# A change to a kernel

A Trainium2 kernel in Tile for eight cores. Each change is traced through the code before it is run; then its result is given, and at the end why.

## The inputs

From the reference program:

~~~python
D_MODEL = 1024
BATCH = 1
SEQ = 2048
DEPTH = 1
CHUNK = 64
PLE_DIM = 256
CONV_WIDTH = D_MODEL // 2
CONV_GROUPS = 8
CONV_K = 3
RWKV_WIDTH = D_MODEL - CONV_WIDTH
RWKV_HEAD = 64
RWKV_HEADS = RWKV_WIDTH // RWKV_HEAD
DECAY_LORA = 64
AICL_LORA = 64
GATE_LORA = 128
D_FF = 2816
FFN_CONV_K = 3
NORM_EPS = 1e-6
GN_EPS = 64e-5
RWKV_COLS = 3 * RWKV_WIDTH + DECAY_LORA + AICL_LORA + GATE_LORA
IN_COLS = 3 * CONV_WIDTH + RWKV_COLS
kernel_name = "hymba_shortconv_rwkv7_convffn_ple"
_drawn_inputs = setup_float32
def setup_float32(seed: int = 0) -> dict:
    key = jax.random.key(0)
    ks = jax.random.split(key, 32)
    n = lambda k, shape, scale: jax.random.normal(k, shape, jnp.float32) * scale
    gain = lambda k, shape: 1.0 + 0.02 * jax.random.normal(k, shape, jnp.float32)
    L = DEPTH
    return {
        "x": n(ks[0], (BATCH, SEQ, D_MODEL), 1.0),
        "p": n(ks[1], (DEPTH, BATCH, SEQ, PLE_DIM), 1.0),
        "mix_norm_g": gain(ks[2], (L, D_MODEL)),
        "w_in": n(ks[3], (L, D_MODEL, IN_COLS), D_MODEL ** -0.5),
        "conv_mix_w": n(ks[4], (L, CONV_K, CONV_WIDTH), CONV_K ** -0.5),
        "rwkv_mu": jax.random.uniform(ks[5], (L, RWKV_COLS), jnp.float32),
        "rwkv_w0": jax.random.uniform(ks[6], (L, RWKV_WIDTH), jnp.float32, -4.0, 1.0),
        "rwkv_w_up": n(ks[7], (L, DECAY_LORA, RWKV_WIDTH), 0.1 * DECAY_LORA ** -0.5),
        "rwkv_a0": n(ks[8], (L, RWKV_WIDTH), 0.5),
        "rwkv_a_up": n(ks[9], (L, AICL_LORA, RWKV_WIDTH), 0.5 * AICL_LORA ** -0.5),
        "rwkv_g_up": n(ks[10], (L, GATE_LORA, RWKV_WIDTH), GATE_LORA ** -0.5),
        "rwkv_k_k": 0.85 + n(ks[11], (L, RWKV_WIDTH), 0.05),
        "rwkv_k_a": 1.0 + n(ks[12], (L, RWKV_WIDTH), 0.05),
        "rwkv_r_k": n(ks[13], (L, RWKV_HEADS, RWKV_HEAD), 0.1),
        "rwkv_gn_w": gain(ks[14], (L, RWKV_WIDTH)),
        "rwkv_gn_b": n(ks[15], (L, RWKV_WIDTH), 0.02),
        "w_out": n(ks[16], (L, D_MODEL, D_MODEL), D_MODEL ** -0.5),
        "ffn_norm_g": gain(ks[17], (L, D_MODEL)),
        "ffn_w_up": n(ks[18], (L, D_MODEL, 2 * D_FF), D_MODEL ** -0.5),
        "ffn_conv_w": n(ks[19], (L, FFN_CONV_K, 2 * D_FF), FFN_CONV_K ** -0.5),
        "ffn_conv_b": n(ks[20], (L, 2 * D_FF), 0.02),
        "ffn_w_down": n(ks[21], (L, D_FF, D_MODEL), D_FF ** -0.5),
        "ple_w_proj": n(ks[22], (L, PLE_DIM, D_MODEL), PLE_DIM ** -0.5),
        "ple_norm_g": gain(ks[23], (L, D_MODEL)),
        "ple_gate_norm_g": gain(ks[24], (L, D_MODEL)),
        "ple_w_gate": n(ks[25], (L, D_MODEL, D_MODEL), D_MODEL ** -0.5),
        "final_norm_g": gain(ks[26], (D_MODEL,)),
    }
def setup_float32(seed=0):
    import zlib
    import numpy as np
    out = dict(_drawn_inputs(seed))
    spreads = {}
    factors = {'rwkv_w_up': 8.0,
     'rwkv_k_k': 7.025,
     'rwkv_k_a': 3.366,
     'rwkv_gn_w': 8.0,
     'rwkv_gn_b': 8.0,
     'ffn_norm_g': 4.933,
     'ffn_conv_b': 4.942,
     'ple_norm_g': 64.0,
     'ple_gate_norm_g': 64.0,
     'final_norm_g': 7.856}
    for name, (base, spread) in spreads.items():
        noise = np.random.default_rng([zlib.crc32(name.encode()), seed]).standard_normal(out[name].shape)
        drawn = base * np.exp(spread * noise) if base else spread * noise
        out[name] = __import__('jax').numpy.asarray(drawn.astype(out[name].dtype))
    for name, factor in factors.items():
        out[name] = (out[name] * factor).astype(out[name].dtype)
    return out
def setup_inputs():
    return {k: jnp.asarray(v).astype(jnp.bfloat16) for k, v in setup_float32(0).items()}
~~~

## The kernel

This version passes the check below. Parts that the changes do not touch are left out, as marked.

~~~python
import numpy as np
import concourse.bass as bass
import concourse.tile as tile
from concourse import mybir
from concourse.libnrt import ArmIdentity
from concourse.kernels.custom_comms.operand import get_peer_info
F32 = mybir.dt.float32
F16 = mybir.dt.float16
BF = mybir.dt.bfloat16
AF = mybir.ActivationFunctionType
OP = mybir.AluOpType
KAP = 0.5 * float(np.exp(-0.5))
# ... lines 13 to 17 left out
def _consts():
    i = np.arange(128)
    ident = (i[:, None] == i[None, :]).astype(np.float32)
# ... lines 21 to 28 left out
    cen = ident - blk / 64.0
# ... lines 30 to 36 left out
    return np.concatenate([ident, mask, blk, cen, sel0, sel1, ii, low, mlow, sel0 + sel1, cums, 0 * blk + 1, pair], 1).astype(np.float16)
# ... lines 38 to 48 left out
def kernel(tc, ins, outs):
    nc = tc.nc
    V, S, G, PE, SY = nc.vector, nc.scalar, nc.gpsimd, nc.tensor, nc.sync
# ... lines 52 to 55 left out
    pid_v = V.partition_id()
    grp = [list(range(8))]
# ... lines 58 to 60 left out
    psum = tc.alloc_tile_pool(name="ps", bufs=4, space=bass.MemoryType.PSUM)
    psum2 = tc.alloc_tile_pool(name="ps2", bufs=2, space=bass.MemoryType.PSUM)
    psum3 = tc.alloc_tile_pool(name="ps3", bufs=2, space=bass.MemoryType.PSUM)
# ... lines 64 to 67 left out
    def pc2(dt=F32):
        return psum2.tile([128, 512 if dt == F32 else 1024], dt, name="pc", tag="pc")
# ... lines 70 to 72 left out
    rpool = tc.alloc_tile_pool(name="rwkv", bufs=1)
# ... lines 74 to 78 left out
    S.activation(warm[:], nh[:], AF.Sqrt, scale=0.0, bias=epsc[:, 0:1])
    def warm_act(func, dep):
        n = dep.shape[0]
        S.activation(warm[0:n, 0:1], dep, func, scale=0.0, bias=one[0:n, :])
    one = cpool.tile([128, 1], F32, name="one")
# ... lines 84 to 87 left out
    def busy(n):
        for _ in range(n):
            PE.matmul(pz[:, 0:256], lhsT=zw[:, 0:128], rhs=zw[:], start=True, stop=True)
    busy(29)
    g_mix = rpool.tile([128, 1024], BF, name="g_mix", tag="Kb")
    S.dma_start(out=g_mix[:], in_=ins["mix_norm_g"][0, :].partition_broadcast(128))
# ... lines 94 to 97 left out
    for tt in range(2):
        SY.dma_start(out=xt[:, tt, :], in_=x_in[0, bass.ds(row0 + tt * 128, 128), :])
    roff = SY.snap((pid * 256 + 2046) % 2048)
    SY.dma_start(out=xh[:], in_=x_in[0, bass.ds(roff, 2), :].rearrange("r (k f) -> (r k) f", k=8), cond=pid > 0, bounds_check="skip_entire_dma")
    cst = cpool.tile([128, cdat.shape[1]], F16, name="cst")
    S.dma_start(out=cst[:, 0:128], in_=cdram[:, 0:128])
    g16 = rpool.tile([16, 128], BF, name="g16", tag="g16")
    for i in range(2):
        S.dma_start(out=g16[8 * i:8 * i + 8, :], in_=ins["mix_norm_g"][0, :].rearrange("(k f) -> k f", k=8))
    ident = cst[:, 0:128]
# ... lines 108 to 110 left out
    sel = [cst[:, 640:768], cst[:, 768:896]]
# ... lines 112 to 122 left out
        (eng or S).dma_start(out=t[:], in_=ap.partition_broadcast(128))
# ... lines 124 to 153 left out
        t = (pool or wpool).tile([128, 2048], BF, name="w", tag="w")
        if after is not None:
            G.tensor_copy(t[0:2, 0:1], after[:, 0:1])
        v = t[:].rearrange("p (k c) -> p k c", k=kk)
        SY.dma_start(out=v, in_=src)
        return v
    w_in = ins["w_in"][0].rearrange("(ko p) c -> p ko c", p=128)
    def win(c0, n):
        return [wload(w_in[:, :, c0 + 256 * i:c0 + 256 * i + 256], 8) for i in range(n)]
    wl = win(3072, 1)
    SY.dma_start(out=cst[:, 128:], in_=cdram[:, 128:])
    SY.dma_start(out=wup[0:64, :], in_=ins["rwkv_w_up"][0])
    SY.dma_start(out=wup[64:65, :], in_=ins["rwkv_w0"][0:1, :])
    SY.dma_start(out=aup[64:128, :], in_=ins["rwkv_a_up"][0])
    wk = win(2048, 2)
    wr = win(1536, 2)
    wv = win(2560, 2)
    wc, wx, wb = [], [], []
    for i in range(2):
        wc += win(1024 + 256 * i, 1)
        wx += win(256 * i, 1)
        wb += win(512 + 256 * i, 1)
    wppv = wload(ins["ple_w_proj"][0].rearrange("(k p) c -> p k c", p=128), 2)
    w_o = ins["w_out"][0].rearrange("(ko p) c -> p ko c", p=128)
    wo = [wload(w_o[:, 2 * i:2 * i + 2, :], 2) for i in range(4)]
    w_u = ins["ffn_w_up"][0].rearrange("(ko p) c -> p ko c", p=128)
    junk = ppool.tile([128, 1024], BF, name="junk")
    def rstd_of(ss, n, tag):
        ms = ppool.tile([128, n], F32, name="ms_" + tag)
        V.tensor_scalar(ms[:], ss, 1.0 / 1024.0, EPS, OP.mult, OP.add)
        rs = ppool.tile([128, n], F32, name="rs_" + tag)
        G.tensor_tensor(rs[:], ms[:], nh[:, 0:n], OP.pow)
        return rs
    hT = rpool.tile([128, 8, 258], F16, name="hT")
    ss0 = ppool.tile([128, 4], F32, name="ss0")
    V.memset(ss0[:], 0.0)
    xg = rpool.tile([128, 2, 1024], F16, name="xg", tag="GM")
    xgh = rpool.tile([16, 128], F16, name="xgh", tag="AR")
    rms = rpool.tile([128, 3, 128], F16, name="rms", tag="PTa")
    b2 = rpool.tile([16, 2], F32, name="b2", tag="b2")
    b16 = rpool.tile([16, 16], F32, name="b16", tag="b16")
    prt = pc2(BF)
    identb = cpool.tile([128, 128], BF, name="identb")
    V.tensor_copy(identb[:], ident)
    def prow_T():
        PE.transpose(prt[:, 0:42], prow[:], identb[0:42, 0:42])
    ET = mybir.EngineType
    order0 = tc.manual_schedule(engines={ET.PE, ET.Activation, ET.DVE, ET.Pool})
    order0.__enter__()
    def square(tt, n, src):
        S.activation(junk[0:n, 0:src.shape[1]], src, AF.Square, scale=1.0 / 32.0, accum_out=ss0[0:n, tt:tt + 1])
    def root(tt, n, src):
        S.activation(ss0[0:n, tt:tt + 1], src, AF.Sqrt, bias=epsc[0:n, 0:1])
    def diag(tt, n):
        V.reciprocal(ss0[0:n, tt:tt + 1], ss0[0:n, tt:tt + 1])
        V.tensor_scalar_mul(rms[0:n, tt, 0:n], ident[0:n, 0:n], ss0[0:n, tt:tt + 1])
    tp = [[ps(), ps()] for _ in range(2)]
    def turned(tt):
        for k in range(8):
            PE.matmul(tp[tt][k // 4][:, (k % 4) * 128:(k % 4) * 128 + 128], lhsT=xg[:, tt, k * 128:(k + 1) * 128], rhs=rms[:, tt, :],
                      start=True, stop=True)
    def turned_out(tt, hh, eng):
        eng(hT[:, 4 * hh:4 * hh + 4, 2 + 128 * tt:130 + 128 * tt], tp[tt][hh][:].rearrange("p (k t) -> p k t", k=4))
    V.tensor_reduce(b2[:], ident[0:16, 0:16].rearrange("p (r k) -> p r k", r=2), mybir.AxisListType.X, OP.add)
    V.tensor_copy(b16[:].rearrange("p (r k) -> p r k", r=2), b2[:].rearrange("p (r o) -> p r o", o=1).broadcast_to([16, 2, 8]))
    for tt in range(2):
        V.tensor_tensor(xg[:, tt, :], xt[:, tt, :], g_mix[:], OP.mult)
        square(tt, 128, xt[:, tt, :])
        root(tt, 128, ss0[:, tt:tt + 1])
    square(2, 16, xh[:])
    diag(0, 128)
    V.tensor_tensor(xgh[:], xh[:], g16[:], OP.mult)
    turned(0)
# ... lines 227 to 233 stand in the diff
    busy(2)
    turned(1)
    diag(2, 16)
    busy(2)
    PE.matmul(ph[:, 16:32], lhsT=xgh[:], rhs=rms[0:16, 2, 0:16], start=True, stop=True)
# ... lines 239 to 245 stand in the diff
    bln = cpool.tile([128, 1], F32, name="bln")
    V.memset(bln[:], GN_EPS)
    par = cpool.tile([128, 64], F32, name="par")
    V.tensor_copy(par[:, 0:42], prt[:, 0:42])
    omu = cpool.tile([128, 14], F32, name="omu")
    V.tensor_scalar(omu[:], par[:, 0:14], -1.0, 1.0, OP.mult, OP.add)
    def pc(nm, i):
        return par[:, off[nm] + i:off[nm] + i + 1]
    hw0 = cpool.tile([128, 8], F32, name="hw0")
    V.tensor_scalar_mul(hw0[:], par[:, off["rwkv_w0"]:off["rwkv_w0"] + 8], 0.5)
    V.tensor_scalar_mul(hw0[:, 4:8], hw0[:, 4:8], -1.0)
    hka = cpool.tile([128, 8], F32, name="hka")
    V.tensor_scalar_mul(hka[:, 0:4], par[:, off["rwkv_k_a"]:off["rwkv_k_a"] + 4], -0.5)
    V.tensor_scalar(hka[:, 4:8], hka[:, 0:4], 1.0, None, OP.add)
    cfp = cpool.tile([128, 188], F32, name="cfp")
    cw, fpar = cfp[:, 0:12], cfp[:, 12:188]
    ASC = 1.0 / 64.0
    fv = fpar.rearrange("p (j n) -> p j n", n=44)
    blkr = rpool.tile([128, 4, 128], F16, name="blkr")
    def late_consts():
        fp = pcv(BF)
        PE.transpose(fp[:, 0:12], crow[:], identb[0:12, 0:12])
        for i in range(2):
            PE.transpose(fp[:, 12 + 88 * i:100 + 88 * i], frow[:, i, :], identb[0:88, 0:88])
        V.tensor_copy(cfp[:], fp[:, 0:188])
    def late_scale():
        V.tensor_scalar_mul(fv[:, :, 22:44], fv[:, :, 22:44], ASC)
        for j in range(4):
            V.tensor_scalar_mul(blkr[:, j, :], blk, pc("rk", j))
    order1 = tc.manual_schedule(engines={ET.PE, ET.Activation, ET.DVE, ET.Pool})
    order1.__enter__()
    def proj(w, n, pool=ps):
        p_ = pool()
        for ko in range(8):
            PE.matmul(p_[:, 0:258], lhsT=w[n // 2][:, ko, (n % 2) * 128:(n % 2) * 128 + 128], rhs=hT[:, ko, :], start=ko == 0, stop=ko == 7)
        return p_
    zs = rpool.tile([128, 14, 256], F16, name="zs")
    tmpz = tc.alloc_tile_pool(name="tmpz", bufs=3)
    dpool = tc.alloc_tile_pool(name="dtmp", bufs=2)
    def lerp(p_, m):
        t0 = tmpz.tile([128, 256], F16, name="t0")
        S.activation(t0[:], p_[:, 2:258], AF.Copy, scale=omu[:, m:m + 1])
        V.scalar_tensor_tensor(zs[:, m, :], p_[:, 1:257], par[:, m:m + 1], t0[:], OP.mult, OP.add)
    def v3(ap):
        return ap.rearrange("p (c t) -> p c t", c=4)
    tw = rpool.tile([128, 256], F16, name="tw", tag="tw")
    tg = rpool.tile([128, 256], F16, name="tg")
    sg = rpool.tile([128, 256], F16, name="sg")
    thw = rpool.tile([128, 2, 512], F16, name="thw", tag="Pa")
    tha = rpool.tile([128, 4, 256], F16, name="tha", tag="tha")
    kkr = rpool.tile([128, 4, 256], F16, name="kkr", tag="kkr")
    sq = rpool.tile([128, 4, 256], BF, name="sq", tag="ec")
    rc = rpool.tile([128, 16], F32, name="rc")
    rhi = rpool.tile([128, 16], BF, name="rhi")
    Tall = rpool.tile([128, 3, 8, 128], F16, name="Tall", tag="PTa")
    T = {}
    for c in (1, 2, 3):
        T[c] = Tall[:, c - 1, :, :]
        G.tensor_copy(T[c][64:128, :, :], low[64:128, :].rearrange("p (o t) -> p o t", o=1).broadcast_to([64, 8, 128]))
    k2 = rpool.tile([128, 4, 256], F16, name="k2")
    nb = rpool.tile([128, 4, 256], F16, name="nb", tag="nb")
    AR = rpool.tile([128, 2, 4, 256], BF, name="AR", tag="AR")
    Bh = rpool.tile([128, 4, 256], BF, name="Bh", tag="Bh")
    Kh = rpool.tile([128, 4, 256], BF, name="Kh", tag="Kh")
    Bb = rpool.tile([128, 4, 256], F16, name="Bb", tag="Bb")
    Kb = rpool.tile([128, 4, 256], F16, name="Kb", tag="Kb")
    bon = rpool.tile([128, 4, 256], F16, name="bon", tag="bon")
    dcol = rpool.tile([128, 4, 4], F32, name="dcol")
    yT = rpool.tile([128, 8, 256], F16, name="yT")
    scr = rpool.tile([128, 4608], F32, name="scr", tag="rcv")
    ep = scr[:, 0:1040].rearrange("p (j c t) -> p j c t", j=4, c=4)
    em = scr[:, 1040:2064].rearrange("p (j c t) -> p j c t", j=4, c=4)
    stg = scr[:, 2064:4112].rearrange("p (n u a t) -> p n u a t", n=8, u=2, a=2)
    V.memset(tw[64:128, :], 1.0)
    def cumsum(j):
        p_ = pc2()
# ... lines 322 to 333 left out
    def decay_in():
        for w in range(2):
            p_ = pc2()
# ... lines 337 to 339 left out
        p_ = pcv()
# ... lines 341 to 349 left out
        p_ = cumsum(j)
# ... lines 351 to 358 left out
    def prep_r(j):
        V.tensor_tensor(v3(AR[:, 0, j, :]), v3(kkr[:, j, :]), ep[:, j, :, 0:64], OP.mult)
        G.tensor_tensor(v3(AR[:, 1, j, :]), v3(zs[:, j, :]), ep[:, j, :, 1:65], OP.mult)
    def prep_b(j):
# ... lines 363 to 365 left out
        V.tensor_tensor(v3(Bh[:, j, :]), v3(nb[:, j, :]), em[:, j, :, :], OP.mult)
# ... lines 367 to 369 left out
    p_ = proj(wk, 0)
# ... lines 371 to 420 left out
        p_ = proj(wv, n, pcv if n == 3 else ps)
        S.activation(zs[:, 8 + n, :], p_[:, 2:258], AF.Copy, scale=omu[:, 8 + n:9 + n])
        S.activation(vsh[n][:], p_[:, 1:257], AF.Copy, scale=par[:, 8 + n:9 + n])
    def mix_v():
        for n in range(4):
            V.tensor_tensor(zs[:, 8 + n, :], zs[:, 8 + n, :], vsh[n][:], OP.add)
    later = []
    def conv_steps():
        for n in range(4):
            got = []
            for nm, w in (("cg", wc), ("cx", wx), ("cb", wb)):
                p_ = pcv()
                for ko in range(8):
                    PE.matmul(p_[:, 0:258], lhsT=w[n // 2][:, ko, (n % 2) * 128:(n % 2) * 128 + 128], rhs=hT[:, ko, :], start=ko == 0, stop=ko == 7)
                    if ko == 7:
                        t = dpool.tile([128, 258], F16, name=nm, bufs=3)
                        S.copy(t[:], p_[:, 0:258])
# ... lines 438 to 440 left out
            def finish(n=n, got=got):
# ... lines 442 to 446 left out
                for sh in (1, 0):
                    cs_ = dpool.tile([128, 256], F16, name="cs")
                    E.tensor_scalar_mul(cs_[:], cx[:, sh:sh + 256], cw[:, 4 * sh + n:4 * sh + n + 1])
                    E.tensor_tensor(cv[:], cv[:], cs_[:], OP.add)
# ... lines 451 to 454 left out
    def fill(n):
        for _ in range(n):
            if next(filler, 0) == 0:
                break
# ... lines 459 to 462 left out
    def ev(dst, src):
        cnt[0] += 1
        (S.copy if cnt[0] % 2 else V.tensor_copy)(dst, src)
    HALF = (((0, 0), (1, 1)), ((1, 0), (0, 1)))
    def pairs():
        for hp in HALF:
            for hd in range(8):
                for w, c in hp:
                    yield w, hd, c, slice(64 * c, 64 * c + 64)
# ... lines 472 to 478 left out
    PP = rpool.tile([128, 4, 16, 64], F16, name="PP", tag="PP")
    P = [PP[:, 0, :, :], PP[:, 1, :, :]]
    PT = [PP[:, 2, :, :], PP[:, 3, :, :]]
    TT = [rpool.tile([128, 16, 64], F16, name="TT%d" % i, tag="TT%d" % i) for i in range(2)]
    pl = [pc2(), pc2()]
    def m4(ap):
        return ap.rearrange("p (u a t) -> p u a t", u=1, a=1).broadcast_to([128, 2, 2, 64])
    def gram(jp, w):
        pe = [ps(), ps()]
        for c in range(2):
            sl = slice(64 * c, 64 * c + 64)
            tk = slice(128 * w + 64 * c, 128 * w + 64 * c + 64)
            for q in range(2):
                j = 2 * jp + q
                for e in range(2):
                    fs = slice(64 * e, 64 * e + 64)
                    PE.matmul(pe[e][sl, 256 * q:256 * q + 128], lhsT=Bh[fs, j, tk], rhs=AR[fs, :, j, tk], start=True, stop=True)
                for e in range(2):
                    fs = slice(64 * e, 64 * e + 64)
                    PE.matmul(pe[e][sl, 256 * q + 128:256 * q + 256], lhsT=Kh[fs, j, tk], rhs=AR[fs, :, j, tk], start=True, stop=True)
                for e in range(2):
                    fs = slice(64 * e, 64 * e + 64)
                    PE.matmul(pl[e][sl, 64 * (4 * w + j):64 * (4 * w + j) + 64], lhsT=AR[fs, 0, j, tk], rhs=Bh[fs, j, tk], start=True, stop=True)
        return pe
    masks = []
    def gram_out(jp, w, pe):
        for e in range(2):
            u0 = 8 * w + 4 * jp + e
            pv_ = pe[e][:].rearrange("p (u a t) -> p u a t", u=2, a=4)
            n = 4 * jp + 2 * w + e
            V.tensor_tensor(GM[:, u0:u0 + 3:2, 0::2, :], pv_[:, :, 0::2, :], m4(mask[:, 0:64]), OP.mult)
            S.copy(stg[:, n, :, :, :], pv_[:, :, 1::2, :])
            masks.append((u0, stg[:, n, :, :, :]))
    def tokmaj(srct, dst, dt, idn, ev):
        p_ = pcv(dt)
# ... lines 514 to 516 left out
        ev(dst, p_[:].rearrange("p (u k) -> p u k", k=64))
# ... lines 518 to 520 left out
    for w in range(2):
        fill(4)
        gram_out(1, w, gram(1, w))
    tokmaj(AR[:, 0, :, :], X0[:, :, 0:64], BF, identb[:], S.copy)
    for e in range(2):
        V.tensor_tensor(P[0][:, e::2, :], pl[e][:].rearrange("p (u t) -> p u t", t=64), rpt(mlow, 8), OP.mult)
    for w in range(2):
        V.tensor_tensor(TT[0][:, 8 * w:8 * w + 8, :], GM[:, 8 * w:8 * w + 8, 0, :], ii.rearrange("p (o t) -> p o t", o=1).broadcast_to([128, 8, 64]), OP.add)
    fill(8)
# ... lines 530 to 536 left out
    for c4 in range(4):
        G.tensor_tensor(dg[c4].rearrange("p (j e) k -> p j (e k)", e=2),
                        ident.rearrange("p (o t) -> p o t", o=1).broadcast_to([128, 4, 128]),
                        dcol[:, :, c4:c4 + 1].broadcast_to([128, 4, 128]), OP.mult)
    for n, (u0, sv) in enumerate(masks):
# ... lines 542 to 544 left out
    def vtok(w):
        p_ = pcv()
        for j in range(4):
            PE.matmul(p_[:, 128 * j:128 * j + 128], lhsT=zs[:, 8 + j, 128 * w:128 * w + 128], rhs=cen, start=True, stop=True)
        S.copy(Vt[:, 8 * w:8 * w + 8, :], p_[:].rearrange("p (u k) -> p u k", k=64))
    def akv():
        pu = [ps(), ps()]
        for w, hd, c, sl in pairs():
            u = 8 * w + hd
            PE.matmul(pu[w][sl, 64 * hd:64 * hd + 64], lhsT=GM[sl, u, 2, :], rhs=Vt[sl, u, :], start=True, stop=True)
        for w in range(2):
            (V.tensor_copy if w else S.copy)(X0[:, 8 * w:8 * w + 8, 64:128], pu[w][:].rearrange("p (u k) -> p u k", k=64))
    def fl(t, w):
        return t[:, 8 * w:8 * w + 8, :].rearrange("p a b -> p (a b)")
    pT_ = [pc2(), pc2()]
    def t_step(lv):
        Pn, Tc, Tn = P[lv % 2], TT[(lv - 1) % 2], TT[lv % 2]
        for w, hd, c, sl in pairs():
            u = 8 * w + hd
            PE.matmul(pT_[w][sl, 64 * hd:64 * hd + 64], lhsT=Pn[sl, u, :], rhs=Tc[sl, u, :], start=False, stop=lv == 5,
                      skip_group_check=True)
        for w in range(2):
            (V.tensor_copy if w else S.copy)(fl(Tn, w), pT_[w][:])
    for lv in range(1, 6):
# ... lines 569 to 575 left out
        for w, hd, c, sl in pairs():
            u = 8 * w + hd
            PE.matmul(pp[w][sl, 64 * hd:64 * hd + 64], lhsT=pt_of(sl, u), rhs=Pc[sl, u, :], start=True, stop=True)
        for w in range(2):
            (V.tensor_copy if w else S.copy)(fl(Pn, w), pp[w][:])
        if lv < 5:
            pq = [ps(), ps()]
            for w, hd, c, sl in pairs():
                u = 8 * w + hd
                PE.matmul(pq[w][sl, 64 * hd:64 * hd + 64], lhsT=Pc[sl, u, :], rhs=pt_of(sl, u), start=True, stop=True)
            for w in range(2):
                (V.tensor_copy if w else S.copy)(fl(PTn, w), pq[w][:])
        if lv == 1:
            for w in range(2):
                PE.matmul(pT_[w][:], lhsT=ident, rhs=fl(TT[0], w), start=True, stop=False, skip_group_check=True)
            late_consts()
            fill(8)
            vtok(0)
        elif lv < 5:
            if lv == 3:
                fill(8)
            t_step(lv - 1)
        if lv == 2:
            vtok(1)
            V.tensor_scalar(sg[:], tg[:], 0.5, 0.5, OP.mult, OP.add)
        if lv == 3:
            flush()
            tokmaj(Bb, Bt[:], F16, ident, S.copy)
        if lv == 4:
            tokmaj(Kb, Kt[:], F16, ident, S.copy)
        if lv == 5:
            akv()
    Tf = TT[1]
    RH = rpool.tile([128, 3, 8, 64], F16, name="RH", tag="PTb")
    pr = {}
    def rh_add(c4, lt, rt, last):
        sl = slice(64 * (c4 % 2), 64 * (c4 % 2) + 64)
        for hd in range(8):
            u = 8 * (c4 // 2) + hd
            PE.matmul(pr[c4][:, 64 * hd:64 * hd + 64], lhsT=lt[sl, u, :], rhs=rt[sl, u, :], start=False,
                      stop=last and hd == 7, skip_group_check=True)
    def rh_start(c4, pool):
        pr[c4] = pool()
        PE.matmul(pr[c4][:], lhsT=isum, rhs=dg[c4], start=True, stop=False, skip_group_check=True)
        rh_add(c4, Vp, Kt, False)
    flush()
    rh_start(1, pcv)
    t_step(5)
    late_scale()
    rh_start(2, pcv)
    X = rpool.tile([128, 16, 128], F16, name="X", tag="Pa")
    for g in range(2):
        px_ = [ps(), ps()]
        for hp in HALF:
            for i in range(4):
                for w, c in hp:
                    u = 8 * w + 4 * g + i
                    sl = slice(64 * c, 64 * c + 64)
                    PE.matmul(px_[w][sl, 128 * i:128 * i + 128], lhsT=Tf[sl, u, :], rhs=X0[sl, u, :], start=True, stop=True)
        for w in range(2):
            ev(X[:, 8 * w + 4 * g:8 * w + 4 * g + 4, :].rearrange("p a b -> p (a b)"), px_[w][:])
    pt1 = [pc2(), pc2()]
    for g in range(2):
        ov = pt1[g][0:64, :].rearrange("p (h f) -> p h f", h=4)
        PE.matmul(ov[:, :, 0:64], lhsT=isum[:, 0:64], rhs=dg[0][:, 4 * g:4 * g + 4, :], start=True, stop=False, skip_group_check=True)
        for i in range(4):
            hd = 4 * g + i
            PE.matmul(ov[:, i, 64:128], lhsT=Kt[0:64, hd, :], rhs=Vt[0:64, hd, :], start=False, stop=False, skip_group_check=True)
    for g in range(2):
        ov = pt1[g][0:64, :].rearrange("p (h f) -> p h f", h=4)
        for i in range(4):
            hd = 4 * g + i
            PE.matmul(ov[:, i, :], lhsT=Bt[0:64, hd, :], rhs=X[0:64, hd, :], start=False, stop=i == 3, skip_group_check=True)
        ev(T[1][0:64, 4 * g:4 * g + 4, :].rearrange("p a b -> p (a b)"), pt1[g][0:64, :])
    for c4 in (1, 2, 3):
        if c4 == 3:
            rh_start(3, ps)
        rh_add(c4, X, Bt, True)
        ev(RH[:, c4 - 1, :, :].rearrange("p a b -> p (a b)"), pr[c4][:])
    for c4 in (2, 3):
        for g in range(2):
            p_ = ps()
            for i in range(4):
                hd = 4 * g + i
                PE.matmul(p_[0:64, 128 * i:128 * i + 128], lhsT=RH[:, c4 - 2, hd, :], rhs=T[c4 - 1][:, hd, :], start=True, stop=True)
# ... lines 661 to 682 stand in the diff
    p_ = pcv(BF)
    for tt in range(2):
        for k in range(2):
            PE.transpose(p_[:, (2 * tt + k) * 128:(2 * tt + k + 1) * 128], pt[:, tt, 128 * k:128 * k + 128], identb[:])
    S.copy(pT[:].rearrange("p a b c -> p (a b c)"), p_[:, 0:512])
    FO = rpool.tile([128, 8, 256], F16, name="FO", tag="Xa")
# ... lines 689 to 698 stand in the diff
                for c in range(2):
                    sl = slice(64 * c, 64 * c + 64)
                    PE.matmul(pf[c][:, 64 * hd:64 * hd + 64], lhsT=lt[sl, u, :], rhs=GM[sl, u, gi, :], start=False,
                              stop=lt is X and hd == 7, skip_group_check=True)
        for c in range(2):
            if w + c == 0:
                ev(FO[:, :, 0:64], pf[c][:].rearrange("p (h t) -> p h t", h=8))
            else:
                ev(F0[:, 2 * w + c - 1, :, :].rearrange("p a b -> p (a b)"), pf[c][:])
    for c4 in (1, 2, 3):
        p_ = ps()
        for hd in range(8):
            PE.matmul(p_[:, 64 * hd:64 * hd + 64], lhsT=T[c4][:, hd, :], rhs=F0[:, c4 - 1, hd, :], start=True, stop=True)
        if c4 == 1:
            fill(4)
        ev(FO[:, :, 64 * c4:64 * c4 + 64], p_[:].rearrange("p (h t) -> p h t", h=8))
    g1 = rpool.tile([128, 4, 256], F16, name="g1", tag="Bb")
    g2 = rpool.tile([128, 4, 256], F16, name="g2", tag="Kb")
    def gate_bonus(j):
        p_ = ps()
        PE.matmul(p_[:, 0:256], lhsT=gup[:, 128 * j:128 * j + 128], rhs=sg[:], start=True, stop=True)
        PE.matmul(p_[:, 256:512], lhsT=blkr[:, j, :], rhs=bon[:, j, :], start=True, stop=True)
        return p_
    def gate_out(j, p_):
        b_ = dpool.tile([128, 256], F16, name="b_", tag="a_")
        V.tensor_tensor(b_[:], p_[:, 256:512], zs[:, 8 + j, :], OP.mult)
        yield
        V.scalar_tensor_tensor(g2[:, j, :], b_[:], pc("rwkv_gn_b", j), p_[:, 0:256], OP.add, OP.mult)
        yield
    po = [[None] * 2 for _ in range(2)]
    def po_start(tt):
        for hh in range(2):
            po[tt][hh] = ps()
            PE.matmul(po[tt][hh][:], lhsT=identb[:], rhs=xt[:, tt, 512 * hh:512 * hh + 512], start=True, stop=False)
            po_add(tt, hh, (0, 1, 2))
    def po_add(tt, hh, ks, stop=False):
        for k in ks:
# ... lines 736 to 769 stand in the diff
            S.activation(g1[:, r_, :], gp[r_][:, 0:256], AF.Copy, scale=pc("rwkv_gn_w", r_))
    fill(8)
    pO, lnv = [], []
    for jj in range(2):
        p_ = pc2()
        pO.append(p_)
        for q in range(2):
            for e in range(2):
                hd = 4 * jj + 2 * q + e
                PE.matmul(p_[64 * e:64 * e + 64, 256 * q:256 * q + 256], lhsT=MI[:, hd, :], rhs=FO[:, hd, :], start=True, stop=True)
    ogt = rpool.tile([128, 2, 512], F32, name="ogt", tag="Pa")
    osqs = [dpool.tile([128, 512], BF, name="osq", tag="dc") for _ in range(2)]
    for jj in range(2):
        S.activation(osqs[jj][:], pO[jj][:], AF.Square)
    fill(8)
    for _ in bonus:
        pass
    pvc = pcv()
    for jj in range(2):
        osq = osqs[jj]
        for q in range(2):
            for tt in range(2):
                PE.matmul(pvc[:, 8 * tt + 4 * jj + 2 * q:8 * tt + 4 * jj + 2 * q + 2], lhsT=osq[:, 256 * q + 128 * tt:256 * q + 128 * tt + 128],
                          rhs=pair, start=True, stop=True)
        V.tensor_tensor(ogt[:, jj, :], pO[jj][:], g1[:, 2 * jj:2 * jj + 2, :].rearrange("p a b -> p (a b)"), OP.mult)
    S.activation(rc[:], pvc[:, 0:16], AF.Sqrt, scale=1.0 / 128.0, bias=bln[:, 0:1])
    flush()
    po_start(1)
    V.reciprocal(rc[:], rc[:])
    V.tensor_copy(rhi[:], rc[:])
    for jj in range(2):
        p_ = pcv()
        for q in range(2):
            for tt in range(2):
                expand(p_[:, 256 * q + 128 * tt:256 * q + 128 * tt + 128], tt, 4 * jj + 2 * q)
        on = dpool.tile([128, 512], F16, name="on")
        V.tensor_tensor(on[:], ogt[:, jj, :], p_[:], OP.mult)
        gg2 = g2[:, 2 * jj:2 * jj + 2, :].rearrange("p a b -> p (a b)")
        V.tensor_tensor(yT[:, 4 + 2 * jj:6 + 2 * jj, :].rearrange("p a b -> p (a b)"), on[:], gg2, OP.add)
    po_start(0)
    warm_act(AF.Silu, rc[:, 0:1])
    x1 = ppool.tile([128, 2, 1024], F32, name="x1")
    hal = rpool.tile([2, 9, 1024], F16, name="hal", tag="rcv")
    G.memset(hal[:, 0, :], 0.0)
    def halves(i):
        return slice(512 * i, 512 * i + 512)
    pr1 = ppool.tile([128, 2, 2], F32, name="pr1")
    hT2 = ppool.tile([128, 8, 258], F16, name="hT2")
    hr1 = rpool.tile([128, 2, 1024], F16, name="hr1", tag="GM")
    rs1 = ppool.tile([128, 2, 1], F32, name="rs1")
    hlast = rpool.tile([128, 1024], F16, name="hlast", tag="AR")
    rms2 = rpool.tile([128, 2, 128], F16, name="rms2", tag="PTa")
    def norm_transpose(tt, pool):
        V.tensor_scalar_mul(rms2[:, tt, :], ident, rs1[:, tt, :])
        got = []
        for hh in range(2):
            p_ = pool()
            got.append(p_)
            for k in range(4):
                PE.matmul(p_[:, 128 * k:128 * k + 128], lhsT=hr1[:, tt, 512 * hh + k * 128:512 * hh + (k + 1) * 128], rhs=rms2[:, tt, :],
                          start=True, stop=True)
        return got
    def norm_copy(tt, hh, got):
        c0 = 2 + 128 * tt
        (S.copy if hh else V.tensor_copy)(hT2[:, 4 * hh:4 * hh + 4, c0:c0 + 128], got[hh][:].rearrange("p (k t) -> p k t", k=4))
    def rwkv_half(tt):
        for kk in range(2):
            for hh in range(2):
                for k in (2 * kk, 2 * kk + 1):
                    PE.matmul(po[tt][hh][:], lhsT=yT[:, 4 + k, 128 * tt:128 * tt + 128], rhs=wo[2 + k // 2][:, k % 2, halves(hh)],
                              start=False, stop=False)
    def po_end(tt):
        for hh in range(2):
            po_add(tt, hh, (3,), True)
    def norm_sq(tt, hh):
        S.activation(junk[:, halves(hh)], po[tt][hh][:], AF.Square, scale=1.0 / 32.0, accum_out=pr1[:, tt, hh:hh + 1])
        if hh == 0:
            G.tensor_scalar(pr1[:, tt, 0:1], pr1[:, tt, 0:1], EPS, None, OP.add)
        else:
            G.tensor_tensor(rs1[:, tt, :], pr1[:, tt, 0:1], pr1[:, tt, 1:2], OP.add)
# ... lines 850 to 852 left out
    def copy_x1(tt):
        for hh in range(2):
            (S.copy if hh else V.tensor_copy)(x1[:, tt, halves(hh)], po[tt][hh][:])
# ... lines 856 to 877 left out
    pt1_ = norm_transpose(1, pc2)
# ... lines 879 to 882 left out
    with tc.collective(replica_groups=grp, shared_outs=[hal[:, 1:9, :]], sems=1) as cc:
        inc = cc.remote_dma_broadcast_einops(hal[:, 1:9, :], hlast[126:128, :], remote_sem=cc.sems[0], repeat="R p f -> S p R f")
        cc.wait_inc(cc.sems[0], inc, acquire=[hal[:, 1:9, :]])
# ... lines 886 to 889 left out
    def up_mm(w, base, p_, c0, c1, ks=range(8)):
# ... lines 891 to 895 left out
    early = [(w01[0], 0, pcv()), (w01[1], 0, pcv()), (w01[0], 128, pc2()), (w01[1], 128, pc2())]
    for w, base, p_ in early:
        up_mm(w, base, p_, 130, 258)
    for hh in range(2):
        S.copy(x1[:, 1, halves(hh)], po[1][hh][:])
    pt0_ = norm_transpose(0, ps)
    hm = ppool.tile([2, 1024], F16, name="hm")
    V.tensor_copy(hm[:], hal[:, bass.ds(pid_v, 1), :].rearrange("p o f -> p (o f)"))
    ph2 = early[3][2][:, 300:316].rearrange("p (k t) -> p k t", t=2)
    for k in range(8):
        PE.matmul(ph2[:, k, :], lhsT=hm[:, 128 * k:128 * k + 128], rhs=ident[0:2, 0:2], start=True, stop=True)
# ... lines 907 to 909 left out
    for w, base, p_ in early:
# ... lines 911 to 916 left out
    fpool = tc.alloc_tile_pool(name="ffn", bufs=1, reuse_waits="tile")
# ... lines 918 to 922 left out
    def ple_end():
        sspv = ssp[:].rearrange("p (a b) -> p a b", b=2)
        V.tensor_tensor(ssq[:], sspv[:, :, 0], sspv[:, :, 1], OP.add)
# ... lines 926 to 930 left out
    def pany():
        cyc[0] += 1
        return ((ps, pc2, ps, pcv) if ch < 10 else (ps, pcv, ps))[cyc[0] % (4 if ch < 10 else 3)]()
    def up_post(p_, n):
        cvt = tpool.tile([128, 256], F32, name="cvt", bufs=5)
        S.activation(cvt[:], p_[:, 2:258], AF.Identity, scale=fv[:, 2, n:n + 1], bias=fv[:, 3, n:n + 1])
        V.scalar_tensor_tensor(cvt[:], p_[:, 1:257], fv[:, 1, n:n + 1], cvt[:], OP.mult, OP.add)
        V.scalar_tensor_tensor(cvt[:], p_[:, 0:256], fv[:, 0, n:n + 1], cvt[:], OP.mult, OP.add)
# ... lines 939 to 943 left out
    for ch in range(11):
# ... lines 945 to 952 left out
        for q in range(2):
            n = 2 * ch + q
            tiles = []
            for i, w in enumerate((w1, w2)):
                p_ = early[2 * q + i] if ch == 0 else pany()
                if ch:
                    up_mm(w, 128 * q, p_, 0, 258)
                tiles.append(up_post(p_, 22 * i + n))
            glu(n, *tiles)
    w_d = ins["ffn_w_down"][0].rearrange("(ko p) c -> p ko c", p=128)
    wd = [wload(w_d[:, 2 * i:2 * i + 2, :], 2, w2pool, hm) for i in range(11)]
    w_g = ins["ple_w_gate"][0].rearrange("(ko p) c -> p ko c", p=128)
    wg = [wload(w_g[:, 2 * i:2 * i + 2, :], 2) for i in range(4)]
    hT3 = fpool.tile([128, 2, 8, 128], BF, name="hT3")
    ob = fpool.tile([128, 2, 1024], BF, name="ob")
    outv = out[0].rearrange("(r t q) d -> q r t d", t=2, q=128)
    order = tc.manual_schedule(engines={ET.PE, ET.Activation, ET.DVE})
    order.__enter__()
    prg = fpool.tile([128, 2, 2], F32, name="prg")
    hrs = fpool.tile([128, 2, 1], F32, name="hrs")
    xf = fpool.tile([128, 2, 1024], F16, name="xf")
    pro = fpool.tile([128, 2, 3], F32, name="pro")
    pd = {1: [pc2(), pc2()]}
    def down(tt, hh, k0, k1):
        for k in range(k0, k1):
            PE.matmul(pd[tt][hh][:], lhsT=act[:, k, 128 * tt:128 * tt + 128], rhs=wd[k // 2][:, k % 2, halves(hh)],
                      start=k == 0, stop=k == 21)
    def resid(tt, hh):
        xs = x1[:, tt, halves(hh)]
        V.scalar_tensor_tensor(xs, pd[tt][hh][:], 1.0 / ASC, xs, OP.mult, OP.add)
        V.tensor_tensor(hr2[:, tt, halves(hh)], xs, g_gate[:, halves(hh)], OP.mult)
        S.activation(junk[:, halves(hh)], xs, AF.Square, scale=1.0 / 16.0, accum_out=prg[:, tt, hh:hh + 1])
        if hh == 0:
            G.tensor_scalar(prg[:, tt, 0:1], prg[:, tt, 0:1], 4.0 * EPS, None, OP.add)
        else:
            G.tensor_tensor(hrs[:, tt, :], prg[:, tt, 0:1], prg[:, tt, 1:2], OP.add)
            G.tensor_tensor(hrs[:, tt, :], hrs[:, tt, :], nh[:, 0:1], OP.pow)
        G.tensor_tensor(xf[:, tt, halves(hh)], xs, e_[:, tt, halves(hh)], OP.add)
    def transposed(tt, hh):
        pt_ = ps(BF)
        for k in range(4):
            PE.transpose(pt_[:, k * 128:(k + 1) * 128], hr2[:, tt, 512 * hh + k * 128:512 * hh + (k + 1) * 128], identb[:])
        S.copy(hT3[:, tt, 4 * hh:4 * hh + 4, :], pt_[:, 0:512].rearrange("p (k t) -> p k t", k=4))
    PIECES = {1: [(0, 512), (512, 1024)], 0: [(0, 512), (512, 768), (768, 1024)]}
    def gate(tt, c, p_, k0, k1):
        for k in range(k0, k1):
            PE.matmul(p_[:, 0:c[1] - c[0]], lhsT=hT3[:, tt, k, :], rhs=wg[k // 2][:, k % 2, c[0]:c[1]], start=k == 0, stop=k == 7)
    def gated(tt, c, p_):
        n, cs = c[1] - c[0], slice(*c)
        th = tpool.tile([128, 512], F16, name="th", bufs=3)
        S.activation(th[:, 0:n], p_[:, 0:n], AF.Tanh, scale=hrs[:, tt, :])
        V.tensor_tensor(th[:, 0:n], th[:, 0:n], e_[:, tt, cs], OP.mult)
        yield
        V.tensor_tensor(xf[:, tt, cs], xf[:, tt, cs], th[:, 0:n], OP.add)
        yield
    def finish(tt):
        last = len(PIECES[tt]) - 1
        for i, c in enumerate(PIECES[tt]):
            cs = slice(*c)
            if i == 2:
                V.tensor_tensor_reduce(junk[:, cs], xf[:, tt, cs], xf[:, tt, cs], 1.0 / 1024.0, 0.0, OP.mult, OP.add, pro[:, tt, i:i + 1])
            else:
                S.activation(junk[:, cs], xf[:, tt, cs], AF.Square, scale=1.0 / 32.0, accum_out=pro[:, tt, i:i + 1])
            if i == 0:
                G.tensor_scalar(rso[:, tt, :], pro[:, tt, 0:1], EPS, None, OP.add)
            else:
                G.tensor_tensor(rso[:, tt, :], rso[:, tt, :], pro[:, tt, i:i + 1], OP.add)
        for c in PIECES[tt]:
            cs = slice(*c)
            V.tensor_tensor(xg[tt][:, cs], xf[:, tt, cs], g_fin[:, cs], OP.mult)
        G.tensor_tensor(rso[:, tt, :], rso[:, tt, :], nh[:, 0:1], OP.pow)
    route, bits = _to_rank0()
    arrivals = sum(bits[m] for m in range(1, 8))
    gat = [fpool.tile([128, 7, 1024], BF, name="gat%d" % tt) for tt in range(2)]
    def store(tt, r0, r1, src, rows=slice(0, 128), cs=slice(0, 1024)):
# ... lines 1028 to 1034 stand in the diff
        for c in range(0, 1024, n):
            V.tensor_scalar_mul(ob[:, tt, c:c + n], xg[tt][:, c:c + n], rso[:, tt, :])
        store(tt, 0, 1, ob[:, tt:tt + 1, :])
        for arm in tc.SwitchCoreId([ET.Pool], n=ARMS):
            me, peer = route[int(arm)]
            for i, (rows, cs) in enumerate(CUTS[tt]):
                sem = cc.sems[i if tt else 2 + i]
                if me == 0:
                    cc.wait_inc(sem, arrivals, acquire=[g_[rows, :, cs]])
                else:
                    cc.remote_dma(g_[rows, me - 1, cs], ob[rows, tt, cs], remote_sem=sem, pid=peer.peer_pid,
                                  routing_id=peer.peer_routing_id, dma_engine_mask=peer.peer_dma_mask)
        for rows, cs in CUTS[tt]:
            store(tt, 1, 8, g_[rows, :, cs], rows, cs)
    rso = fpool.tile([128, 2, 1], F32, name="rso")
    xg = [wpool.tile([128, 2048], F16, name="w", tag="w") for _ in range(2)]
    for hh in range(2):
        down(1, hh, 0, 16)
    for hh in range(2):
        down(1, hh, 16, 22)
        resid(1, hh)
    pd[0] = [ps(), ps()]
    down(0, 0, 0, 12)
    transposed(1, 0)
    transposed(1, 1)
# ... lines 1060 to 1066 stand in the diff
        gate(1, c, p_, 0, 8)
        for _ in gated(1, c, p_):
            pass
    finish(1)
    down(0, 1, 0, 14)
    transposed(0, 0)
    down(0, 1, 14, 22)
    send(1)
    resid(0, 1)
    pg = list(zip(PIECES[0], (pcv(), pcv(), pc2())))
    for c, p_ in pg[0:2]:
        gate(0, c, p_, 0, 4)
    transposed(0, 1)
    gate(0, *pg[2], 0, 4)
    for c, p_ in pg:
        gate(0, c, p_, 4, 8)
    g0, g1_, g2_ = [gated(0, c, p_) for c, p_ in pg]
    for g_ in (g0, g1_, g0, g2_, g1_, g2_):
        next(g_)
    finish(0)
    send(0)
    cc_ctx.__exit__(None, None, None)
    order.__exit__(None, None, None)
    tpool.release()
    w2pool.release()
    fpool.release()
    psum3.release()
    psum2.release()
    psum.release()
    ppool.release()
    wpool.release()
    cpool.release()
~~~

## The check

Each version is built for the chip and then run in the instruction-level simulator with its race detector on. The run must end, and the outputs must be finite and agree with the reference within bounds. A version can fail by a data race, a semaphore race, a deadlock, NaN or inf, wrong values, a read of memory that it has not written, or a refusal by the build. The simulator fills memory that was never written with NaN and refuses most reads of bytes that still belong to an earlier tile. Tile gives a tile its slot at its first write; tiles of one tag take their slots in the order in which the code first writes them, while other ready work may be reordered; a deadlock over slots is found when the kernel is built.

## Change 1, to the kernel above

~~~diff
--- before.py
+++ after.py
@@ -227,7 +227,6 @@
     ph = pc2()
     PE.matmul(ph[0:16, 0:1], lhsT=b16[:], rhs=ss0[0:16, 2:3], start=True, stop=True)
     diag(1, 128)
-    prow_T()
     turned_out(0, 0, S.copy)
     root(2, 16, ph[0:16, 0:1])
     turned_out(0, 1, V.tensor_copy)
@@ -239,7 +238,7 @@
     turned_out(1, 0, S.copy)
     turned_out(1, 1, V.tensor_copy)
     V.tensor_copy(hT[:, :, 0:2], ph[:, 16:32].rearrange("p (r k) -> p k r", r=2))
-    busy(2)
+    prow_T()
     warm_act(AF.Tanh, hT[:, 0, 130:131])
     g_ple, g_ffn = late_loads()
     order0.__exit__(None, None, None)
@@ -661,22 +660,24 @@
             ev(T[c4][0:64, 4 * g:4 * g + 4, :].rearrange("p a b -> p (a b)"), p_[0:64, :])
         fill(4)
     flush()
-    snd = rpool.tile([64, 8, 2, 64], F16, name="snd", tag="Bh")
-    for g in range(2):
+    snd = rpool.tile([128, 4, 2, 64], F16, name="snd", tag="Bh")
+    for b in range(2):
         p_ = ps()
-        for i in range(4):
-            hd = 4 * g + i
-            PE.matmul(p_[0:64, 128 * i:128 * i + 64], lhsT=T[3][:, hd, 0:64], rhs=RH[:, 2, hd, :], start=True, stop=True)
-            PE.matmul(p_[0:64, 128 * i + 64:128 * i + 128], lhsT=RH[:, 2, hd, :], rhs=T[3][:, hd, 64:128], start=True, stop=True)
-        ev(snd[:, 4 * g:4 * g + 4, :, :].rearrange("p a b c -> p (a b c)"), p_[0:64, :])
+        for h in range(2):
+            for s_ in range(2):
+                hd = 4 * s_ + 2 * b + h
+                up = slice(64 * s_, 64 * s_ + 64)
+                PE.matmul(p_[up, 128 * h:128 * h + 64], lhsT=T[3][:, hd, 0:64], rhs=RH[:, 2, hd, :], start=True, stop=True)
+                PE.matmul(p_[up, 128 * h + 64:128 * h + 128], lhsT=RH[:, 2, hd, :], rhs=T[3][:, hd, 64:128], start=True, stop=True)
+        ev(snd[:, 2 * b:2 * b + 2, :, :].rearrange("p a b c -> p (a b c)"), p_[:, 0:256])
     order1.__exit__(None, None, None)
-    rcv_ = rpool.tile([64, 9, 1024], F16, name="rcv", tag="rcv")
+    rcv_ = rpool.tile([128, 9, 512], F16, name="rcv", tag="rcv")
     rcv = rcv_[:, 1:9, :]
     with tc.collective(replica_groups=grp, shared_outs=[rcv], sems=1) as cc:
         inc = cc.remote_dma_broadcast_einops(rcv, snd[:].rearrange("p a b c -> p (a b c)"), remote_sem=cc.sems[0],
                                              repeat="R p f -> S p R f")
         cc.wait_inc(cc.sems[0], inc, acquire=[rcv])
-    rv = rcv.rearrange("p r (h q k) -> p r h q k", h=8, q=2)
+    rv = rcv.rearrange("p r (h q k) -> p r h q k", h=4, q=2)
     order2 = tc.manual_schedule(engines={ET.PE, ET.Activation, ET.DVE})
     order2.__enter__()
     pT = ppool.tile([128, 2, 2, 128], BF, name="pT")
@@ -689,10 +690,10 @@
     F0 = rpool.tile([128, 3, 8, 64], F16, name="F0", tag="Pb")
     for w in range(2):
         pf = [ps(), ps()]
-        for e in range(2):
-            for c in range(2):
-                PE.matmul(pf[c][:].rearrange("p (h t) -> p h t", t=64)[:, e::2, :], lhsT=sel[e],
-                          rhs=AR[:, 1, :, 128 * w + 64 * c:128 * w + 64 * c + 64], start=e == 0, stop=False, skip_group_check=True)
+        for n, (e, c) in enumerate(((0, 0), (1, 1), (1, 0), (0, 1))):
+            fs = slice(64 * e, 64 * e + 64)
+            PE.matmul(pf[c][:].rearrange("p (h t) -> p h t", t=64)[:, e::2, :], lhsT=sel[e][fs, :],
+                      rhs=AR[fs, 1, :, 128 * w + 64 * c:128 * w + 64 * c + 64], start=n < 2, stop=False, skip_group_check=True)
         for lt, gi in ((Vp, 3), (X, 1)):
             for hd in range(8):
                 u = 8 * w + hd
@@ -736,34 +737,33 @@
             PE.matmul(po[tt][hh][:], lhsT=yT[:, k, 128 * tt:128 * tt + 128], rhs=wo[k // 2][:, k % 2, 512 * hh:512 * hh + 512],
                       start=False, stop=stop)
     gp = [gate_bonus(j) for j in range(4)]
-    Mall = rpool.tile([64, 8, 8, 64], F16, name="Mall", tag="PP")
+    Mall = rpool.tile([128, 8, 4, 64], F16, name="Mall", tag="PP")
     G.memset(Mall[:, 0, :, :], 0.0)
     MI = rpool.tile([128, 8, 64], F16, name="MI", tag="TT0")
     for hd in range(8):
         G.tensor_copy(MI[64:128, hd, :], ii[64:128, :])
+    msel = rpool.tile([128, 4, 64], F16, name="msel", tag="msel")
     bonus = (None for j in range(4) for _ in gate_out(j, gp[j]))
     fill(8)
     for r_ in range(7):
-        Q = [rv[:, r_, 4 * g:4 * g + 4, 1, :] for g in range(2)]
-        dst = [Mall[:, r_ + 1, 4 * g:4 * g + 4, :] for g in range(2)]
         if r_ == 0:
-            V.tensor_copy(dst[0], Q[0])
-            S.copy(dst[1], Q[1])
+            V.tensor_copy(Mall[:, 1, :, :], rv[:, 0, :, 1, :])
         else:
             pm = [pc2(), pc2()]
-            for g in range(2):
-                if g:
-                    PE.matmul(pm[1][0:64, 0:256], lhsT=ident[0:64, 0:64], rhs=Q[1], start=True, stop=False, skip_group_check=True)
-                for i in range(4):
-                    hd = 4 * g + i
-                    PE.matmul(pm[g][0:64, 64 * i:64 * i + 64], lhsT=rv[:, r_, hd, 0, :], rhs=Mall[:, r_, hd, :], start=g == 0,
-                              stop=g == 0 or i == 3, skip_group_check=True)
-            pv_ = [t[0:64, 0:256].rearrange("p (a b) -> p a b", a=4) for t in pm]
-            V.tensor_tensor(dst[0], pv_[0], Q[0], OP.add)
-            S.copy(dst[1], pv_[1])
+            for h, s_ in ((0, 0), (2, 1), (1, 0), (3, 1), (2, 0), (0, 1), (3, 0), (1, 1)):
+                up = slice(64 * s_, 64 * s_ + 64)
+                PE.matmul(pm[h // 2][up, 64 * (h % 2):64 * (h % 2) + 64], lhsT=rv[up, r_, h, 0, :], rhs=Mall[up, r_, h, :], start=True, stop=True)
+            for b in range(2):
+                V.tensor_tensor(Mall[:, r_ + 1, 2 * b:2 * b + 2, :], pm[b][:, 0:128].rearrange("p (a k) -> p a k", a=2),
+                                rv[:, r_, 2 * b:2 * b + 2, 1, :], OP.add)
         if r_ == 6:
-            warm_act(AF.Sqrt, Mall[0:64, 5, 0, 0:1])
-            V.tensor_copy(MI[0:64, :, :], Mall[:, bass.ds(pid_v, 1), :, :].rearrange("p o a b -> p (o a) b"))
+            warm_act(AF.Sqrt, Mall[:, 5, 0, 0:1])
+            V.tensor_copy(msel[64:128, :, :], Mall[64:128, bass.ds(pid_v, 1), :, :].rearrange("p o a b -> p (o a) b"))
+            V.tensor_copy(MI[0:64, 0:4, :], Mall[0:64, bass.ds(pid_v, 1), :, :].rearrange("p o a b -> p (o a) b"))
+            fill(4)
+            pm_ = pc2()
+            PE.matmul(pm_[0:64, 0:256], lhsT=ident[64:128, 64:128], rhs=msel[64:128, :, :].rearrange("p a b -> p (a b)"), start=True, stop=True)
+            V.tensor_copy(MI[0:64, 4:8, :], pm_[0:64, 0:256].rearrange("p (a b) -> p a b", a=4))
         fill(4)
         next(bonus, 0)
         if r_ < 4:
@@ -1028,7 +1028,7 @@
         SY.dma_start(out=outv[rows, r0:r1, tt, cs], in_=src, cond=pid < 1, bounds_check="skip_entire_dma")
     ALL, LO, HI = slice(0, 128), slice(0, 64), slice(64, 128)
     CUTS = {1: [(ALL, slice(0, 512)), (ALL, slice(512, 1024))],
-            0: [(LO, slice(0, 256)), (HI, slice(0, 256)), (ALL, slice(256, 512)), (ALL, slice(512, 768)), (LO, slice(768, 1024)), (HI, slice(768, 1024))]}
+            0: [(LO, slice(0, 256)), (HI, slice(0, 256)), (LO, slice(256, 512)), (HI, slice(256, 512)), (ALL, slice(512, 768)), (LO, slice(768, 1024)), (HI, slice(768, 1024))]}
     def send(tt):
         g_ = gat[tt]
         n = 512 if tt else 256
@@ -1060,7 +1060,7 @@
     down(0, 0, 12, 22)
     resid(0, 0)
     pg = [pc2(), pc2()]
-    cc_ctx = tc.collective(replica_groups=grp, shared_outs=[g_[:] for g_ in gat], sems=8)
+    cc_ctx = tc.collective(replica_groups=grp, shared_outs=[g_[:] for g_ in gat], sems=9)
     cc = cc_ctx.__enter__()
     cc.wait_entry_barrier(synchronizes=[g_[:] for g_ in gat])
     for c, p_ in zip(PIECES[1], pg):
~~~

### Trace

1. Inventory, in diff order.
- `prow_T()` moves from before `turned_out(0, 0, S.copy)` to the place of the last `busy(2)` (tile `prt`, tag "pc", two slots).
- `snd` becomes [128,4,2,64] (tag "Bh") and `rcv_` becomes [128,9,512] (tag "rcv"); `rv` uses h=4.
- The `sel[e]` matmuls into `pf` contract over 64 rows in a new order.
- `Mall` becomes [128,8,4,64] (tag "PP"). There is a new `msel` (tag "msel") and a new `pm_` (tag "pc"), and the recurrence over `r_` is rewritten.
- `CUTS[0]` grows from six cuts to seven, and `sems` from 8 to 9.

2. `prt`. Could the later first write upset slots or readers? The tag has two slots; `ph` is now written first and `prt` second. The only printed reader is `V.tensor_copy(par[:, 0:42], prt[:, 0:42])`, after `order0.__exit__`, still behind the write. `ph` is last read by the `hT[:, :, 0:2]` copy, which does not need `prt`. Nothing waits in a circle, and the removed `busy(2)` wrote only `pz`, a scratch result.

3. `snd` indices. `hd = 4 * s_ + 2 * b + h`.
- b=0 gives hd 0, 4, 1, 5 and b=1 gives 2, 6, 3, 7. Head hd sits on half `s_ = hd // 4`, at local index hd mod 4.
- Each product is [128,64] by [128,64] and lands on 64 partitions at 0 or 64, in columns 0:64, 64:128, 128:192 or 192:256. So `p_[:, 0:256]` is wholly written on both halves before `ev` reads it.
- Every matmul has `start=True` and nothing accumulates, so clearing a bank's bits harms nothing.
- Bytes per partition are 4·2·64·2 = 1024, against 2048 for `Bh`.

4. Exchange. The source is [128,512] and the destination [128,8,512]; "R p f -> S p R f" fits both. `rcv_` takes 9·512·2 = 9216 B, and `scr` under the same tag holds 4608·4 = 18432 B. The wait uses the returned `inc`, so no literal count needs altering, and `acquire=[rcv]` covers what `rv` reads. The row of 512 splits as 4·2·64, the layout of `snd`. Row 0 of `rcv_` is never read.

5. `pf`, flags. The order is (e0,c0), (e1,c1), (e1,c0), (e0,c1), with `start=n < 2`. The first two start `pf[0]` and `pf[1]`, once each. The Trainium skill's PSUM page says a first matmul clears the bits of the whole bank on the written quadrants, and a later one without the flag overwrites where the bit is clear. So the third writes the odd heads of `pf[0]` and the fourth the even heads of `pf[1]` by overwrite, in disjoint columns. `Vp` and `X` then add to set bits.

6. `pf`, values. Does halving the contraction drop terms? `gram` places head 2j+e on rows `fs` of `AR`; the output takes `e::2`. The other half holds the other head's data, so those rows of `sel[e]` must contribute zero for the full form to be right. The constants' definition is left out, but the mathematics of the earlier form needs that.

7. `pf`, collisions. The matmuls now use row tiles 0 and 64, which may overlap, and two row tiles of one tiling mode must not write one bank and quadrant together.
- n=0 (row 0, `pf[0]`) may overlap n=1 (row 64, `pf[1]`): different banks.
- n=2 (row 64, `pf[0]`) needs the rows that n=1 uses. The TensorE page states that matmuls start and complete in program order, so n=0 is complete once n=1 is.
- n=3 (row 0, `pf[1]`) starts no earlier than n=2, hence after n=1.
- `Vp` c=0 (row 0, `pf[0]`) needs n=3's rows, so n=2 is done; c=1 (row 64, `pf[1]`) follows it.
No two row tiles meet in one bank; the listed order of tuples closes it.

8. Recurrence, first trips. r_=0 copies `rv[:, 0, :, 1, :]` [128,4,64] to `Mall[:, 1]`. At r_=1 the matmul takes `rv[up, 1, h, 0, :]` and `Mall[up, 1, h, :]`, both on the same 64 rows, into the same 64 output partitions. For h=0..3 and both halves all eight pairs appear: (0,0),(2,1),(1,0),(3,1),(2,0),(0,1),(3,0),(1,1). Banks h//2 each get columns 0:128 on both halves, so `pm[b][:, 0:128]` is fully written before the add. The add has one PSUM input and one SBUF input, shapes [128,2,64]. r_=3 and r_=6 are alike; r_=6 writes index 7, the last.

9. Collisions here. The one adjacent meeting is (3,1) then (2,0): bank 1, row tiles 64 and 0. Their outputs are partitions 64:128 and 0:64. The PSUM page reports collisions per bank and quadrant, and different quadrants as clean. `HALF` moves from (1,1) to (1,0) with the same geometry, halves disjoint too. Later pairs alternate banks.

10. Slots. Each trip after r_=0 opens two "pc" tiles freed by its two adds. `pm_` takes one after r_=6's adds, and `pO` follows. `gp` holds the four `ps` slots and is not competed for here; the printed filler uses `pcv`. On VectorE the `msel` copy precedes the PE read, and `fill(4)` between them needs neither. No cycle.

11. Selection.
- `msel[64:128]` is copied from `Mall[64:128, pid]`; only those rows are read, so the unwritten lower half is harmless.
- `ident[64:128, 64:128]` is a 64 identity: rows 64:128 move to partitions 0:64, into `MI[0:64, 4:8]`, which are heads 4+h. `MI[0:64, 0:4]` comes from the lower half, heads 0..3, and the upper rows come from `ii`. All of `MI` is written before `lhsT=MI[:, hd, :]`.
- F16 through an identity returns the same F16 values.
- `Mall` takes 4096 B under an 8192 B tag; `msel` adds 512 B. The total cannot be formed, and growth is small.
- `warm_act` now takes 128 rows, as the call with `hT[:, 0, 130:131]` does; scale 0 and bias one give Sqrt(1).

12. Gather. i runs 0..6 for tt=0, giving sems 2..8; tt=1 uses 0 and 1. With `sems=9` the last index is 8, and no semaphore is shared. The two new cuts (64 rows, 256:512) together cover the former one, with disjoint acquires. Each waits for `arrivals`, and LO and HI cuts of the same size already count that way. Senders and rank 0 walk the same list, and the stores cover every row and column once.

13. Weighing. No place yields a fault. The riskiest new access is the 64-row pair of writes to one `pf` bank, closed by `((0, 0), (1, 1), (1, 0), (0, 1))`, which keeps each row tile's same-bank successor behind an earlier matmul on its own rows. What remains open is unseen space in `rpool` and the unseen constants. The forecast is that the version should pass.

Verdict before the run: it passes the check (chance of passing: 85 in 100).

### Result

The version failed with a data race.

~~~text
concourse.bass_interp.WorkerRaceCondition: Worker process crashed during simulation: 1 (exit code 1), 2 (exit code 1), 3 (exit code 1), 4 (exit code 1), 5 (exit code 1), 6 (exit code 1), 7 (exit code 1), 8 (exit code 1)
Worker 1 raised bass_rust.PsumBankConflict: PSUM bank conflict (core 0): PE WRITE(ps_1657) and the earlier PE WRITE(ps_1657) both use PSUM bank 0, partitions 0-31, and nothing orders them: the earlier instruction is PE instruction #2001 and engine PE is only synchronized with PE instructions through #1955. PSUM collision: two Tensor Engine matmuls from different row tiles (stationary operands at SBUF partitions 0 and 64, tiling mode 64x128) write the same PSUM bank quadrant (partitions 0-127 and 0-127) without ordering. The PE array runs different row tiles of one tiling mode concurrently; on  [cut]
Prior Instruction I-1659 :  PE Matmult out=[dt.float32@ps_1657_set:[[512, 128], [128, 4], [1, 64]]] in=[dt.bfloat16@AR_343_set+1024:[[2048, 64], [256, 4], [1, 64]], dt.float16@cst_167_set+640:[[1540, 64], [1, 128]]] start_tensor_calc=True stop_tensor_calc=False tile_size=(64, 128) tile_position=(0, 0) ldweights=False  layer=timed_kernel
Current Instruction I-1661 :  PE Matmult out=[dt.float32@ps_1657_set+64:[[512, 128], [128, 4], [1, 64]]] in=[dt.bfloat16@AR_343_set+132096:[[2048, 64], [256, 4], [1, 64]], dt.float16@cst_167_set+99328:[[1540, 64], [1, 128]]] start_tensor_calc=False stop_tensor_calc=False tile_size=(64, 128) tile_position=(64, 0) ldweights=False  layer=timed_kernel
Prior Instruction Traceback:
File "kernel.py", line 695, in kernel
PE.matmul(pf[c][:].rearrange("p (h t) -> p h t", t=64)[:, e::2, :], lhsT=sel[e][fs, :],
~~~

## Trying a fix

The message, cut after "concurrently; on", names two writes to `ps_1657`, bank 0. I-1659 is `(0, 0)`: cst offset 640, row tile 0, even heads of `pf[0]`. I-1661 is `(1, 0)`: 99328 = 64*1540+768, row tile 64, odd heads (+64). Both write partitions 0-127 with tiling mode 64x128. The matmul between them writes `pf[1]` on rows 64:128 and orders nothing on rows 0:64; step 7 wrongly took queue order as enough. `lhsT=sel[e][fs, :]` with `rhs=AR[fs, ...]` set it off. The `(1, 1)`, `(0, 1)` pair and the first `Vp` matmuls repeat the slip. A repair can keep two row tiles out of one bank: contracting over all 128 rows does so without new slots or waits. Elsewhere `up` and `HALF` give each row tile its own output quadrants.

~~~diff
--- before.py
+++ after.py
@@ -691,8 +691,8 @@
     for w in range(2):
         pf = [ps(), ps()]
-        for n, (e, c) in enumerate(((0, 0), (1, 1), (1, 0), (0, 1))):
-            fs = slice(64 * e, 64 * e + 64)
-            PE.matmul(pf[c][:].rearrange("p (h t) -> p h t", t=64)[:, e::2, :], lhsT=sel[e][fs, :],
-                      rhs=AR[fs, 1, :, 128 * w + 64 * c:128 * w + 64 * c + 64], start=n < 2, stop=False, skip_group_check=True)
+        for e in range(2):
+            for c in range(2):
+                PE.matmul(pf[c][:].rearrange("p (h t) -> p h t", t=64)[:, e::2, :], lhsT=sel[e],
+                          rhs=AR[:, 1, :, 128 * w + 64 * c:128 * w + 64 * c + 64], start=e == 0, stop=False, skip_group_check=True)
         for lt, gi in ((Vp, 3), (X, 1)):
             for hd in range(8):
~~~

The restored matmuls use all 128 rows, and afterwards `pf[c]` meets only the row tile at 64*c, as in the version that passed. The build ended before the simulation, so space for `msel`, slots and `sems=9` are settled. The main risk is a fault hidden later: the recurrence on both halves, the move through `pm_`, or the seven cuts. The recurrence's row tiles write separate quadrants, and `pm_` reuses its slot only after a VectorE read, so passing is likely. Chance of passing: 86 in 100.

The patched version passed the check.

The run confirms that the restored `sel[e]` matmuls clear the race and that the rest of change 1 passes with them, values included; the patched version was not run on a chip. The patch cures the fault. It takes back the 64-row contraction and the interleaved order of the `pf` matmuls and keeps every other part of change 1. The race through the first `Vp` matmuls was read from the code; no run reported it separately.

## Why change 1 failed

The rule stands in the message and on the Trainium skill's PSUM page: different row tiles may not access one bank at the same time, and software must order them. Tile gives two TensorE instructions only queue order, which does not suffice across row tiles. Before the change each `sel[e]` matmul spanned all 128 rows, and `Vp` and `X` brought only one row tile to each `pf[c]`.

Overlapping writes of this kind raise an error or spoil sums on trn2. Whether the matmul between keeps this pair apart on a chip is not settled.

The trace in hindsight. Step 7 went wrong, and step 13 rested on it. Step 7 named the hazard and this very pair, then dismissed it: "n=0 is complete once n=1 is", ending "No two row tiles meet in one bank".

In-order completion says only that n=0 ends no later than n=1. It does not make n=2 wait for n=1 to end. The TensorE page has the drain of one matmul overlap the fill of the next, and row tiles run concurrently. So sharing rows with n=1 was taken as a completion wait, which no printed line supplies.

The printed code sufficed: e = 0 and e = 1 both write `pf[0][:]` over all 128 partitions from rows 0 and 64, with no consumer between.

Step 9 reached a sound end: the `up` slices put the two row tiles on different quadrants, and the patched version passes with that recurrence. The message does not touch steps 5 and 6: it reports neither flags nor columns as the fault, and no values of the halved form were compared in any run.

To carry over. When a change splits a matmul's contraction into partition halves, list the row tile, tiling mode, bank and output quadrants of each write: two row tiles of one tiling mode on one bank and quadrant need a real ordering, and neither queue order nor, as here, a matmul of the later row tile placed between them counts as one for the checker.
